# A change to a kernel

A Trainium2 kernel in raw Bass. Each change is traced through the code before it is run; then its result is given, and at the end why.

## The inputs

From the reference program:

~~~python
D_MODEL = 1024
BATCH = 1
SEQ = 1024
DEPTH = 1
SSM_WIDTH = 512
SSM_GROUP = 16
SSM_GROUPS = SSM_WIDTH // SSM_GROUP
SSM_STATE = 64
ATT_HEADS = 8
ATT_HEAD_DIM = 64
ATT_WIDTH = ATT_HEADS * ATT_HEAD_DIM
KV_LATENT = 128
IDX_HEADS = 4
IDX_HEAD_DIM = 64
TOPK_MAX = 256
Q_BLOCK = 128
FFN_HIDDEN = ((-(-8 * D_MODEL // 3) + 255) // 256) * 256
IN_SIZES = (SSM_WIDTH, ATT_WIDTH, KV_LATENT, IDX_HEADS * IDX_HEAD_DIM, IDX_HEAD_DIM, IDX_HEADS, D_MODEL, D_MODEL)
D_IN = sum(IN_SIZES)
EPS = 1e-6
D_A = 512
D_B = 512
N_HEADS = 8
HEAD_DIM = 64
D_C = N_HEADS * HEAD_DIM
CONV_WIDTH = 31
CHUNK = 128
N_GROUPS_B = 4
GROUP_DIM_B = D_B // N_GROUPS_B
N_BRANCHES = 3
SPLIT_SIZES = (N_BRANCHES * D_MODEL, 2 * D_A, D_A, 2 * D_B, D_B, D_C, D_C, D_C, D_C, N_HEADS)
N_IN = N_BRANCHES * D_MODEL + 3 * D_A + 3 * D_B + 4 * D_C + N_HEADS
_first_inputs = second_inputs
_narrow_inputs = second_inputs
_drawn_inputs = setup_inputs
def setup_inputs(seed=0):
    out = dict(first_inputs(seed))
    for name, value in second_inputs(seed + 1).items():
        if name != "x":
            out[name + "_2"] = value
    return out
def setup_inputs(seed=0):
    import zlib
    import numpy as np
    out = dict(_drawn_inputs(seed))
    spreads = {}
    factors = {'norm1_g': 4.098,
     'ssm_a_re': 64.0,
     'ssm_a_im': 42.072,
     'ssm_log_dt': 48.152,
     'ssm_b_re': 58.04,
     'ssm_b_im': 63.072,
     'ssm_c_re': 59.2,
     'ssm_c_im': 58.544,
     'b_ssm_glu': 8.0,
     'kv_norm_g': 7.339,
     'idx_k_norm_g': 8.0,
     'q_norm_g_2': 2.845,
     'k_norm_g_2': 2.746}
    for name, (base, spread) in spreads.items():
        noise = np.random.default_rng([zlib.crc32(name.encode()), seed]).standard_normal(out[name].shape)
        drawn = base * np.exp(spread * noise) if base else spread * noise
        out[name] = jnp.asarray(drawn.astype(out[name].dtype))
    for name, factor in factors.items():
        out[name] = (out[name] * factor).astype(out[name].dtype)
    return out
~~~

## The kernel

This version passes the check below. Parts that the changes do not touch are left out, as marked.

~~~python
import math
from contextlib import ExitStack
# ... lines 3 to 8 stand in the diff
ACT = mybir.ActivationFunctionType
AX = mybir.AxisListType
ds = bass.ds
P = 128
SEQ = 1024
D = 1024
KD = D // P
TT = SEQ // P
HALF = 512
EPS = 1e-6
NEG = -1e30
# ... lines 20 to 25 left out
HEADS, HD = 8, 64
LAT = 128
IDX_HEADS = 4
TOPK = 256
FFN = 2816
FT = FFN // P
IN_XS, IN_Q, IN_GA, IN_GB = 0, 512, 1476, 2500
KI_TILE = 7
D_A = 512
# ... lines 35 to 37 left out
W2_Q, W2_K, W2_V, W2_CZ, W2_F = 6144, 6656, 7168, 7680, 8192
# ... lines 39 to 44 left out
SLOTS, SLOT_CHUNKS = 4, 9
# ... lines 46 to 52 left out
def chained(eng, sem):
    state = {"n": 0, "base": 0}
    def step(ins):
        state["n"] += 1
        ins.then_inc(sem, 1)
        eng.wait_ge(sem, state["base"] + state["n"])
    def enter(i, per):
        state["start"] = state["n"]
        state["base"] = i * per
        state["per"] = per
    def leave(times):
        assert state["n"] - state["start"] == state["per"], state
        state["n"] = state["start"] + state["per"] * times
        state["base"] = 0
    step.enter, step.leave = enter, leave
    return step
def weight_plan():
    one, alone = (1, 1, 1, 1), (1, 2, 3, 4)
    stages = [("mod1", 4, one, 0, alone), ("xs", 1, one, 4, alone),
              ("in2", 2, one, 4, alone), ("ssm_out", 4, (1, 2, 1, 2), 6, (1, 3, 4, 6)),
              ("att_out", 4, one, 4, alone), ("w_out", 2, one, 4, alone), ("ffn_up", 11, one, 4, alone),
              ("ffn_down", 8, one, 1, one), ("a_in", 2, one, 4, alone), ("a_z", 1, one, 4, alone),
# ... lines 75 to 84 stand in the diff
PLAN = weight_plan()
def out_tile_plan():
    counts = [("x_t", 8), ("norm1", 1), ("xs", 4), ("in2", 8), ("c_norm", 1), ("ki_norm", 1), ("idx", 24),
# ... lines 88 to 94 stand in the diff
        n += k
    return plan
TILE = out_tile_plan()
# ... lines 98 to 105 left out
FULL_TILES = TOPK // P
def mask_at(qt):
    return P * qt * (qt + 1) // 2
OUT_OF_REACH = -3.0e38
# ... lines 110 to 112 left out
def build_program(nc, x, c, w_mod, b_mod, norm1_g, w_in, ssm_a_re, ssm_a_im, ssm_log_dt, ssm_b_re, ssm_b_im,
# ... lines 114 to 117 left out
    ctx = ExitStack()
    with ctx:
        def sb(name, shape, dt=F32):
# ... lines 121 to 131 stand in the diff
            sizes = {k: v for k, v in zip(names, shape)}
            return flat.rearrange(f"p ({' '.join(names)}) -> p {' '.join(names)}", **sizes)
        uT = at(0, KD, SEQ)
        ring = at(32, SLOTS, SLOT_CHUNKS, P)
        hT = at(50, KD, SEQ)
# ... lines 137 to 161 left out
        masks = at(164, mask_at(TT))
# ... lines 163 to 172 left out
        attT = at(114, 4, SEQ)
# ... lines 174 to 202 stand in the diff
        cz_s = at(131, 4, SEQ)
# ... lines 204 to 209 stand in the diff
        modT = sb("modT", [P, 48])
        gain1 = sb("gain1", [P, KD])
        cond = sb("cond", [P, KD])
# ... lines 213 to 215 left out
        w_idxT = sb("w_idxT", [P, TT, IDX_HEADS])
        decay_q = sb("decay_q", [P, TT, HEADS])
# ... lines 218 to 224 stand in the diff
        row_sum, row_inv = sb("row_sum", [P, 4]), sb("row_inv", [P, 4])
        def vec(name, k=0):
            if name in A_ROWS:
                r = A_ROWS[name]
            elif name in B_ROWS:
                r = P + B_ROWS[name]
            else:
                r = P + HEAD_ROWS[name]
            return vecT[:, r + k:r + k + 1]
        psT = ctx.enter_context(nc.psum_tensor("psT", [P, 4, HALF], F32))
        psX = ctx.enter_context(nc.psum_tensor("psX", [P, 4, HALF], F32))
        def pair(n):
            return psT[:, 2 * (n % 2):2 * (n % 2) + 2, :].rearrange("p a b -> p (a b)")
        def logits_pair(a):
            return psT[:, 2 * (a % 2):2 * (a % 2) + 2, :].rearrange("p a b -> p (a b)")
        def probs_of(a):
            return probs[a % 4] if a < HEADS * TT else probs2[a % 4]
# ... lines 242 to 247 stand in the diff
        slot_used = sem("slot_used")
        tile_ready = sem("tile_ready")
        tile_out = sem("tile_out")
# ... lines 251 to 272 left out
        idx_masked, masks_ready = sem("idx_masked"), sem("masks_ready")
        stage_free, merged_done = sem("stage_free"), sem("merged_done")
        logits_ready, max_ready, exp_ready, probs_ready = (
            sem("logits_ready"), sem("max_ready"), sem("exp_ready"), sem("probs_ready"))
        pt_ready, pt_out, ov_ready, ov_out = sem("pt_ready"), sem("pt_out"), sem("ov_ready"), sem("ov_out")
        x_back, h_ready, hid_ready, u2_ready = sem("x_back"), sem("h_ready"), sem("hid_ready"), sem("u2_ready")
        x2_ready, hn_ready = sem("x2_ready"), sem("hn_ready")
        down_used, bias_set, merged_free, scaled_free, silu_free = (
            sem("down_used"), sem("bias_set"), sem("merged_free"), sem("scaled_free"), sem("silu_free"))
        x2_spilled, x2_back, w2_in, f_in = sem("x2_spilled"), sem("x2_back"), sem("w2_in"), sem("f_in")
        glu_done, conv_done, centred, ln_done, a_done = (
            sem("glu_done"), sem("conv_done"), sem("centred"), sem("ln_done"), sem("a_done"))
# ... lines 285 to 295 stand in the diff
            for t in range(TT):
                sp.dma_start(x_rows[:, t, :], x[0, t * P:(t + 1) * P, :]).then_inc(x_in[t], 16)
            def columns(w, first, chunks=KD, row=0):
# ... lines 299 to 306 left out
                    sp.wait_ge(tile_ready, TILE[name] + p["tiles"] * i + p["done"][s])
            def stream(name, load):
                p = PLAN[name]
                for s in range(SLOTS):
                    if p["before"]:
                        wait_slot_free(p["before"], s, PLAN[p["before"]]["groups"] - 1)
                    load(s, 0)
                if p["groups"] > 1:
                    with sp.Fori(1, p["groups"]) as i:
                        for s in range(SLOTS):
                            wait_slot_free(name, s, i - 1)
                            load(s, i)
            def consecutive(w, first_column):
                def load(s, i):
                    sp.dma_start(ring[:, s, 0:KD, :], columns(w, first_column + P * (SLOTS * i + s)))\
                        .then_inc(slot_in[s], 16)
                return load
# ... lines 324 to 365 left out
            def att_out_load(s, i):
# ... lines 367 to 369 left out
                else:
                    sp.dma_start(ring[:, s, 0:KD, :], columns(wi, IN_GB + P * m)).then_inc(slot_in[s], 16)
            def ffn_up_load(s, i):
                w = (w_ffn_gate, w_ffn_up)[s % 2][0]
                sp.dma_start(ring[:, s, 0:KD, :], columns(w, P * (2 * i + s // 2))).then_inc(slot_in[s], 16)
            def ffn_down_load(s, i):
# ... lines 376 to 381 stand in the diff
                    return
                turn = 2 * i + s // 2
                first = isinstance(i, int) and turn == 0
                if first:
                    sp.wait_ge(g_ready, 4)
                for k in range(SLOTS):
                    if not first:
                        sp.wait_ge(slot_used, 2 * KD + SLOTS * (turn - 1) + k + 1)
                    sp.dma_start(mod_w[:, k], columns(wm, P * (2 * KD + SLOTS * turn + k))).then_inc(mod_in[k], 16)
            stream("ssm_out", ssm_out_and_mod_load)
            stream("att_out", att_out_load)
# ... lines 393 to 398 stand in the diff
            def a_in_load(s, i):
# ... lines 400 to 410 stand in the diff
            stream("b_v", consecutive(w2, W2_BUV + D_A))
            sp.wait_ge(small_out, 37)
            sp.dma_start(w_f, w2[:, W2_F:W2_F + HEADS].rearrange("(k p) n -> p k n", p=P)).then_inc(f_in, 16)
# ... lines 414 to 420 stand in the diff
                else:
# ... lines 422 to 430 stand in the diff
                sp.wait_ge(tile_out, TILE["w_out2"] + t + 1)
                sp.dma_start(out[0, 2 * P * j:2 * P * (j + 1), HALF * i:HALF * (i + 1)].rearrange("(b p) n -> p b n", p=P),
# ... lines 433 to 436 left out
        def _(pool):
# ... lines 438 to 441 left out
            pool.affine_select(out=ident[:, :], in_=ident[:, :], compare_op=ALU.not_equal, fill=1.0, base=0,
                               pattern=[[-1, P]], channel_multiplier=1).then_inc(consts_set, 1)
# ... lines 444 to 465 left out
            pool.wait_ge(u_ready, KD)
# ... lines 467 to 473 stand in the diff
                if qt >= FULL_TILES:
                    pool.wait_ge(idx_summed, qt - FULL_TILES + 1)
                pool.wait_ge(idx_masked, qt + 1)
                pool.affine_select(out=own, in_=own, compare_op=ALU.is_ge, base=0, pattern=[[-1, P]],
                                   fill=NEG if qt < FULL_TILES else OUT_OF_REACH, channel_multiplier=1)\
# ... lines 479 to 482 left out
            with pool.Fori(0, PLAN["ssm_out"]["groups"]) as i:
                step.enter(i, 2)
                for half in range(2):
# ... lines 486 to 489 left out
                    pool.tensor_tensor(merged[:, ds(m, 1), :], stage[:, 0:1], stage[:, 2:3], ALU.mult)\
# ... lines 491 to 496 stand in the diff
            pool.wait_ge(rows_set, 1)
# ... lines 498 to 517 stand in the diff
            rows = lambda v: v.rearrange("o (r n) -> (o r) n", n=P)
            flat = lambda v: v.rearrange("(r n) -> r n", n=P)
# ... lines 520 to 570 left out
            def square_tiles(name, src, buf, count, rows_=P, after=None):
                for f in range(count):
                    if f >= 2:
                        act.wait_ge(sq_used, SQ_USED[name] + f - 1)
                    if after:
                        act.wait_ge(after[0], after[1] + f + 1)
                    act.activation(buf[0:rows_, f % 2], src[0:rows_, f], ACT.Square).then_inc(sq_ready, 1)
# ... lines 578 to 694 left out
            def scaled_tiles(name, buf, per_group, gate):
                with act.Fori(0, PLAN[name]["groups"]) as i:
                    for k in range(per_group):
# ... lines 698 to 700 left out
                        act.activation(buf[:, k % 2], pair(n), ACT.Copy).then_inc(tile_out, 1)
            act.wait_ge(merged_done, KD)
# ... lines 703 to 709 stand in the diff
                    act.wait_ge(tile_ready, n + 1 + 4 * i)
                    if k % 2 == 0:
                        act.wait_ge(silu_free, 2 * i + k // 2 + 1)
                        act.activation(ffn_s[:, k // 2], pair(n), ACT.Silu).then_inc(tile_out, 1)
# ... lines 714 to 717 left out
            act.wait_ge(hid_ready, FT)
            for m in range(KD):
                n = TILE["ffn_down"] + m
# ... lines 721 to 731 stand in the diff
                    if k % 2 == 0:
                        act.wait_ge(glu_done, 2 * i + k // 2 + 1)
                    act.activation(stage2[:, k], pair(TILE["a_in"] + k), ACT.Sigmoid if k % 2 else ACT.Copy)\
# ... lines 735 to 740 left out
            plain_tiles("a_z", silu_az, ACT.Silu)
            plain_tiles("b_u", bT, ACT.Copy)
            act.wait_ge(glu_done, 2 + 4)
            plain_tiles("b_z", silu_bz, ACT.Silu)
            for j in range(4):
                n = TILE["b_v"] + j
                act.wait_ge(tile_ready, n + 1)
                for b in range(2):
# ... lines 749 to 755 stand in the diff
            act.wait_ge(v_summed, TT)
# ... lines 757 to 762 stand in the diff
            for m in range(4):
                act.wait_ge(ln_done, m + 1)
                act.activation(aT[:, m], aT[:, m], ACT.Silu, bias=vec("conv_norm_b_2", m)).then_inc(a_silu, 1)
# ... lines 766 to 773 left out
            plain_tiles("c_qk", qT, ACT.Copy)
            plain_tiles("c_qk", kT, ACT.Copy, first=4)
# ... lines 776 to 787 left out
            plain_tiles("c_v", v_c.rearrange("p (j b) n -> p j (b n)", b=2), ACT.Copy)
# ... lines 789 to 793 left out
            act.activation(f_abs[0:HEADS], f_pre[0:HEADS], ACT.Abs).then_inc(f_step, 1)
            act.wait_ge(f_step, 1)
            act.activation(f_abs[0:HEADS], f_abs[0:HEADS], ACT.Exp, scale=-1.0).then_inc(f_step, 1)
            act.wait_ge(f_step, 2)
            act.activation(f_log[0:HEADS], f_abs[0:HEADS], ACT.Ln, bias=1.0).then_inc(f_step, 1)
# ... lines 799 to 816 stand in the diff
# ... lines 817 to 819 left out
            act.wait_ge(q_ready, 8)
            side = lambda h: slice(HD * (h % 2), HD * (h % 2) + HD)
            attention(HEADS * TT, lambda h, qt: qT[side(h), h // 2, qt * P:(qt + 1) * P], side, addend)
            plain_tiles("c_z", cz_s, ACT.Silu)
# ... lines 824 to 827 left out
                    act.wait_ge(tile_ready, TILE["merge2"] + part + 1 + 6 * i)
# ... lines 829 to 835 left out
                    act.wait_ge(tile_ready, TILE["merge2"] + part + 1 + 6 * i)
                    act.activation(gate_s[:, part], pair(TILE["merge2"] + part), ACT.Copy).then_inc(tile_out, 1)
# ... lines 838 to 846 left out
        def _(dve):
# ... lines 848 to 944 left out
            def normed(dst, src, gain, rinv, r=slice(0, P)):
                return dve.scalar_tensor_tensor(dst, src, gain, rinv, ALU.mult, ALU.mult)
# ... lines 947 to 1065 left out
            with dve.Fori(0, PLAN["att_out"]["groups"]) as i:
                step.enter(i, 2)
                for half in range(2):
                    dve.wait_ge(tile_out, TILE["att_out"] + 2 * half + 2 + 4 * i)
                    s0, s1 = stage[:, 2 * half:2 * half + 1], stage[:, 2 * half + 1:2 * half + 2]
                    step(dve.tensor_tensor(s0, s0, s1, ALU.mult))
                    m = merged[:, ds(2 * i + half, 1), :]
                    dve.tensor_tensor(m, m, s0, ALU.add).then_inc(merged_free, 1)
# ... lines 1074 to 1083 stand in the diff
            dve.sem_inc(scaled_free, 2)
            dve.wait_ge(x_back, 16)
# ... lines 1086 to 1097 stand in the diff
                    dve.wait_ge(tile_out, TILE["ffn_up"] + 2 * half + 2 + 4 * i)
                    m = hidden[:, ds(2 * i + half, 1), :]
# ... lines 1100 to 1114 stand in the diff
                dve.wait_ge(tile_out, TILE["a_in"] + 2 * m + 2)
                k = 2 * (m % 2)
                dve.tensor_tensor(conv_in[:, m, PAD:], stage2[:, k], stage2[:, k + 1], ALU.mult).then_inc(glu_done, 1)
# ... lines 1118 to 1129 left out
            dve.wait_ge(tile_out, TILE["b_z"] + 4)
# ... lines 1131 to 1133 left out
            dve.wait_ge(tile_out, TILE["b_v"] + 4)
# ... lines 1135 to 1172 left out
                dve.wait_ge(tile_out, TILE["c_z"] + m + 1)
# ... lines 1174 to 1178 left out
                dve.wait_ge(tile_out, TILE["merge2"] + 6 + 6 * i)
# ... lines 1180 to 1188 left out
        def _(pe):
# ... lines 1190 to 1219 left out
            def arrived(name, s, i):
                p = PLAN[name]
                pe.wait_ge(slot_in[s], p["landed"][s] + p["per"][s] * (i + 1))
            def tile(n, parts, signal=True):
                for h in range(2):
                    for k, (w, a) in enumerate(parts):
                        ins = pe.matmul(pair(n)[:, h * HALF:(h + 1) * HALF], w, a[:, h * HALF:(h + 1) * HALF],
                                        start=k == 0, stop=k == len(parts) - 1)
                return ins
# ... lines 1229 to 1404 left out
            with pe.Fori(0, PLAN["att_out"]["groups"]) as i:
                for s in range(SLOTS):
# ... lines 1407 to 1409 left out
                    src, count = (uT, KD) if s % 2 else (attT, 4)
                    tile(n, [(ring[:, s, k, :], src[:, k]) for k in range(count)]).then_inc(tile_ready, 1)
            def tiles_of(name, src):
                with pe.Fori(0, PLAN[name]["groups"]) as i:
                    for s in range(SLOTS):
                        n = TILE[name] + s
                        arrived(name, s, i)
                        pe.wait_ge(tile_out, n - 1 + SLOTS * i)
                        tile(n, [(ring[:, s, k, :], src[:, k]) for k in range(KD)]).then_inc(tile_ready, 1)
# ... lines 1419 to 1426 stand in the diff
                    i = 2 * i2 + twice
                    n = TILE["ffn_down"] + twice
# ... lines 1429 to 1441 left out
            sums("norm4", squares3, KD, ones[:, :])
            pe.wait_ge(w2_in, 32)
# ... lines 1444 to 1463 stand in the diff
            pe.wait_ge(tile_out, n - 1)
            pe.wait_ge(conv_done, 1)
            tile(n, [(ones[:, :], aT[:, m]) for m in range(4)]).then_inc(tile_ready, 1)
# ... lines 1467 to 1469 left out
            for g_ in range(4):
                n = TILE["b_mix"] + g_
                pe.wait_ge(tile_out, n - 1)
                for t in range(TT):
# ... lines 1474 to 1480 stand in the diff
                pe.wait_ge(sq_ready, SQUARE[name] + 1)
                tile(n, [(head_ones[:, :], squares5[:, k % 2])]).then_inc(tile_ready, 1)
# ... lines 1483 to 1529 stand in the diff
                for j in range(4):
                    n = TILE["w_out2"] + 4 * i + j
                    pe.wait_ge(tile_out, n - 1)
                    for b in range(2):
                        t = 2 * j + b
                        bank = psT[:, 2 * (n % 2) + b, :]
# ... lines 1536 to 1541 stand in the diff
                    ins.then_inc(tile_ready, 1)
# ... lines 1543 to 1561 left out
~~~

## The check

Each version is built for the chip and then run in the instruction-level simulator with its race detector on. The run must end, and the outputs must be finite and agree with the reference within bounds. A version can fail by a data race, a semaphore race, a deadlock, NaN or inf, wrong values, a read of memory that it has not written, or a refusal by the build. The simulator fills memory that was never written with NaN and refuses most reads of bytes that still belong to an earlier tile.

## Change 1, to the kernel above

~~~diff
--- before.py
+++ after.py
@@ -3,6 +3,7 @@
 import concourse.bass as bass
 from concourse import mybir
 F32 = mybir.dt.float32
+F32R = mybir.dt.float32r
 BF16 = mybir.dt.bfloat16
 I32 = mybir.dt.int32
 ALU = mybir.AluOpType
@@ -75,10 +76,13 @@
               ("b_u", 1, one, 4, alone), ("b_z", 1, one, 4, alone), ("b_v", 1, one, 4, (4, 4, 4, 4)),
               ("c_qk", 2, one, 4, alone), ("c_v", 1, one, 4, (4, 4, 4, 4)), ("c_z", 1, one, 4, alone),
               ("merge2", 8, (2, 2, 2, 3), 6, (4, 4, 4, 6)), ("w_out2", 2, one, 4, (4, 4, 4, 4))]
-    plan, landed, before = {}, [0] * SLOTS, None
+    splits = dict(ffn_up=4, a_in=4, a_z=4, b_u=4, b_z=4, b_v=4, c_qk=4, c_v=4, c_z=4, merge2=3)
+    plan, landed, before, split = {}, [0] * SLOTS, None, 0
     for name, groups, loads, tiles, done in stages:
         per = [16 * n for n in loads]
-        plan[name] = dict(groups=groups, landed=list(landed), per=per, tiles=tiles, done=done, before=before)
+        plan[name] = dict(groups=groups, landed=list(landed), per=per, tiles=tiles, done=done, before=before,
+                          split=split, splits=splits.get(name, 0))
+        split += splits.get(name, 0) * groups
         landed = [a + p * groups for a, p in zip(landed, per)]
         before = name
     return plan
@@ -88,7 +92,7 @@
               ("ssm_out", 24), ("q_lat", 8), ("att_v", 4), ("att_out", 16), ("w_out", 8),
               ("norm2", 1), ("ffn_up", 44), ("ffn_down", 8), ("norm3", 1), ("norm4", 1), ("a_in", 8), ("a_z", 4),
               ("b_u", 4), ("b_z", 4), ("b_v", 4), ("a_mean", 1), ("a_var", 1), ("b_mix", 4), ("c_qk", 8), ("q_norm0", 1), ("q_norm1", 1), ("q_norm2", 1), ("q_norm3", 1), ("k_norm0", 1), ("k_norm1", 1), ("k_norm2", 1), ("k_norm3", 1), ("c_v", 4),
-              ("forget", 1), ("decay", 8), ("c_z", 4), ("merge2", 48), ("w_out2", 8)]
+              ("forget", 1), ("c_z", 4), ("merge2", 48), ("w_out2", 8)]
     plan, n = {}, 0
     for name, k in counts:
         plan[name] = n
@@ -121,11 +125,13 @@
             return ctx.enter_context(nc.sbuf_tensor(name, shape, dt))
         def sem(name):
             return ctx.enter_context(nc.semaphore(name))
-        arena = sb("arena", [P, 198 * 256])
+        SPLIT_AT = 50
+        arena_low, arena = sb("arena_low", [P, SPLIT_AT * 256]), sb("arena", [P, (198 - SPLIT_AT) * 256])
         w_ukT_buf, w_uv_buf = sb("w_ukT", [P, 4, P]), sb("w_uv_sb", [P, HEADS * HD])
         def at(kib, *shape):
             n = math.prod(shape)
-            flat = arena[:, int(kib * 256):int(kib * 256) + n]
+            whole, first = (arena, int((kib - SPLIT_AT) * 256)) if kib >= SPLIT_AT else (arena_low, int(kib * 256))
+            flat = whole[:, first:first + n]
             names = "abcde"[:len(shape)]
             if len(shape) == 1:
                 return flat
@@ -174,29 +180,31 @@
         merged = at(82, KD, SEQ)
         stage = at(130, 4, SEQ)
         mod_w = at(146, SLOTS, KD, P)
-        squares2, rinv2 = at(138, 2, SEQ), at(146, SEQ)
-        hidden = at(82, FT, SEQ)
+        squares2, rinv2 = at(170, 2, SEQ), at(178, SEQ)
+        hidden = at(50, FT, SEQ)
+        h2T = at(138, KD, SEQ)
         ffn_s = at(170, 2, SEQ)
         squares3, rinv3 = at(82, 2, SEQ), at(90, SEQ)
         conv_in = at(82, 4, PAD + SEQ)
         aT = at(99, 4, SEQ)
         silu_az = at(115, 4, SEQ)
         mean, squares4, rinv4 = at(131, SEQ), at(135, 2, SEQ), at(143, SEQ)
-        stage2 = at(182, 4, SEQ)
+        stage2 = at(131, 4, SEQ)
+        square_out = at(180, D_A)
         bT = at(147, 4, SEQ)
         v_mix = at(163, TT, D_A)
-        silu_bz = at(182, 4, SEQ)
+        silu_bz = at(131, 4, SEQ)
         w_s_rows = at(179, 4, P)
         w_sT, bias_s = w_ukT_buf, w_uv_buf
         mix_s = at(135, 2, SEQ)
         qT = at(82, 4, SEQ)
         kT = at(115, 4, SEQ)
         v_c = at(163, TT, HEADS * HD)
-        rinv_qk = [at(139, SEQ), at(190, SEQ)]
+        rinv_qk = [at(139, SEQ), at(143, SEQ)]
         squares5 = at(131, 2, SEQ)
         w_f = at(179, KD, HEADS)
         f_pre, f_abs, f_log, decay8 = (at(182 + 4 * k, SEQ) for k in range(4))
-        decay_k = at(50, HEADS, SEQ)
+        decay_k = at(41, 2, SEQ)
         probs2 = [at(131 + 4 * k, SEQ) for k in range(4)]
         probsT2 = at(182, 2, TT, P)
         added = at(190, 2, SEQ)
@@ -204,6 +212,18 @@
         merged2 = at(115, KD, SEQ)
         gate_s = at(163, 6, SEQ)
         out_s = at(187, 2, 2, HALF)
+        arena_base = nc.lookup_mls(arena_low).memorylocations[0].addr
+        assert nc.lookup_mls(arena).memorylocations[0].addr == arena_base + SPLIT_AT * 1024
+        def parts_at(name, kib, *shape, dt=F32R):
+            return nc.alloc_sbuf_tensor_at(name, [P, *shape], dt, offset=arena_base + int(kib * 1024))
+        u_raw2, u_raw3 = parts_at("u_raw2", 82, KD, SEQ, dt=F32), parts_at("u_raw3", 94, KD, SEQ, dt=F32)
+        u_hi = parts_at("u_hi", 0, KD, SEQ)
+        u2_lo, u3_lo = parts_at("u2_lo", 138, KD, SEQ), parts_at("u3_lo", 50, KD, SEQ)
+        w_lo = parts_at("w_lo", 32, SLOTS, SLOT_CHUNKS, P)
+        w_hi = parts_at("w_hi", 182, SLOTS, KD, P)
+        w_hi_end = parts_at("w_hi_end", 190, 2, KD, P)
+        w_f_hi = ctx.enter_context(nc.sbuf_tensor("w_f_hi", [P, KD, HEADS], F32R))
+        w_f_lo = ctx.enter_context(nc.sbuf_tensor("w_f_lo", [P, KD, HEADS], F32R))
         ident, ones, head_ones = sb("ident", [P, P]), sb("ones", [P, P]), sb("head_ones", [P, P])
         causal = sb("causal", [P, P])
         vecT = sb("vecT", [P, P + B_COUNT + C_COUNT])
@@ -218,7 +238,6 @@
         v_sum = sb("v_sum", [P, 2 * TT])
         q_gain = sb("q_gain", [P, 1])
         b_f = sb("b_f", [HEADS, 1])
-        head_rows = at(143, HEADS, P)
         cnt = sb("cnt", [P, 6, IDX_TILES])
         bits = sb("bits", [P, 5, IDX_TILES], I32)
         row_max, row_neg = sb("row_max", [P, 4]), sb("row_neg", [P, 4])
@@ -242,6 +261,7 @@
         def probsT_of(a):
             return (probsT if a < HEADS * TT else probsT2)[:, a % 2]
         x_spill = nc.dram_tensor("x_spill", (P, KD * SEQ), F32, kind="Internal").ap()
+        decay_rows = nc.dram_tensor("decay_rows", (HEADS, SEQ), F32, kind="Internal").ap()
         xs_spill = nc.dram_tensor("xs_spill", (SSM_W, SEQ), F32, kind="Internal").ap()
         ys_spill = nc.dram_tensor("ys_spill", (SSM_W, SEQ), F32, kind="Internal").ap()
         slot_in = [sem(f"slot_in{s}") for s in range(SLOTS)]
@@ -285,11 +305,15 @@
         a_silu = sem("a_silu")
         ws_ready, v_summed, v_ready, mix_free, b_done = (
             sem("ws_ready"), sem("v_summed"), sem("v_ready"), sem("mix_free"), sem("b_done"))
-        q_ready, f_step, f_ready, decay_ready, rows_set = (
-            sem("q_ready"), sem("f_step"), sem("f_ready"), sem("decay_ready"), sem("rows_set"))
+        q_ready, f_step, f_ready, decay_stored, rows_set = (
+            sem("q_ready"), sem("f_step"), sem("f_ready"), sem("decay_stored"), sem("rows_set"))
         added_in, added_ready, c_done = sem("added_in"), sem("added_ready"), sem("c_done")
         gates_free, bias2_set, m2_done = sem("gates_free"), sem("bias2_set"), sem("m2_done")
         out_stored = [sem(f"out_stored{k}") for k in range(2)]
+        split_ready = sem("split_ready")
+        h_spilled, h_back, raw_ready, hi_ready, f_split = (
+            sem("h_spilled"), sem("h_back"), sem("raw_ready"), sem("hi_ready"), sem("f_split"))
+        decay_in = [sem(f"decay_in{k}") for k in range(2)]
         block = ctx.enter_context(nc.Block())
         @block.sync
         def _(sp):
@@ -376,6 +400,9 @@
                 sp.dma_start(ring[:, s, 0:DOWN_CHUNKS[s], :],
                              columns(w_ffn_down[0], P * i, DOWN_CHUNKS[s], P * sum(DOWN_CHUNKS[:s])))\
                     .then_inc(slot_in[s], 16)
+                if isinstance(i, int) and s == SLOTS - 1:
+                    sp.wait_ge(tile_ready, TILE["ffn_up"] + 4 * PLAN["ffn_up"]["groups"])
+                    sp.dma_start(h2T.rearrange("p a b -> p (a b)"), x_spill).then_inc(h_back, 16)
             def ssm_out_and_mod_load(s, i):
                 ssm_out_load(s, i)
                 if s % 2 == 0:
@@ -393,6 +420,8 @@
             sp.wait_ge(tile_ready, TILE["att_v"] + 4)
             sp.dma_start(hT.rearrange("p a b -> p (a b)"), x_spill).then_inc(x_back, 16)
             stream("w_out", consecutive(w_out[0], 0))
+            sp.wait_ge(h_ready, KD)
+            sp.dma_start(x_spill, hT.rearrange("p a b -> p (a b)")).then_inc(h_spilled, 16)
             stream("ffn_up", ffn_up_load)
             stream("ffn_down", ffn_down_load)
             w2 = w_in_2[0]
@@ -400,11 +429,10 @@
                 sp.dma_start(ring[:, s, 0:KD, :], columns(w2, W2_AIN + D_A * (s % 2) + P * (2 * i + s // 2)))\
                     .then_inc(slot_in[s], 16)
             sp.wait_ge(x2_ready, KD)
+            sp.dma_start(x_spill, h2T.rearrange("p a b -> p (a b)")).then_inc(x2_spilled, 16)
             sp.dma_start(w_s_rows, w_s_2[0].rearrange("g t s -> t g s")).then_inc(w2_in, 16)
             sp.dma_start(bias_s[:, :], b_s_2[0].rearrange("g t -> (g t)").partition_broadcast(P)).then_inc(w2_in, 16)
             stream("a_in", a_in_load)
-            sp.wait_ge(hn_ready, KD)
-            sp.dma_start(x_spill, hT.rearrange("p a b -> p (a b)")).then_inc(x2_spilled, 16)
             stream("a_z", consecutive(w2, W2_AZ))
             stream("b_u", consecutive(w2, W2_BUV))
             stream("b_z", consecutive(w2, W2_BZ))
@@ -414,7 +442,19 @@
             sp.dma_start(b_f[:, :], b_f_2.rearrange("o h -> h o")).then_inc(f_in, 16)
             stream("c_qk", consecutive(w2, W2_Q))
             stream("c_v", consecutive(w2, W2_V))
-            stream("c_z", consecutive(w2, W2_CZ))
+            sp.wait_ge(f_ready, 1)
+            sp.dma_start(decay_rows, decay8[0:HEADS, :]).then_inc(decay_stored, 16)
+            sp.wait_ge(decay_stored, 16)
+            sp.wait_ge(tile_ready, TILE["c_v"] + 4)
+            for h in range(HEADS):
+                if h >= 2:
+                    sp.wait_ge(added_in, TT * (h - 1))
+                sp.dma_start(decay_k[:, h % 2], decay_rows[h, :].partition_broadcast(P)).then_inc(decay_in[h % 2], 16)
+            def c_z_load(s, i):
+                if s == 2:
+                    sp.wait_ge(added_in, HEADS * TT)
+                consecutive(w2, W2_CZ)(s, i)
+            stream("c_z", c_z_load)
             def merge2_load(s, i):
                 if s < 3:
                     sp.dma_start(ring[:, s, 0:KD, :], columns(w2, W2_GATE + D * s + P * i)).then_inc(slot_in[s], 16)
@@ -422,9 +462,9 @@
                     sp.dma_start(ring[:, s, 0:4, :], columns(w_a_2[0], P * i, 4)).then_inc(slot_in[s], 16)
                     sp.dma_start(ring[:, s, 4:8, :], columns(w_b_2[0], P * i, 4)).then_inc(slot_in[s], 16)
                 sp.dma_start(ring[:, s, 8:9, :], columns(w_c_2[0], P * i, 1, P * s)).then_inc(slot_in[s], 16)
-            sp.wait_ge(max_ready, 2 * HEADS * TT)
+            stream("merge2", merge2_load)
+            sp.wait_ge(tile_ready, TILE["merge2"] + 6 * (PLAN["merge2"]["groups"] - 1) + 3)
             sp.dma_start(hT.rearrange("p a b -> p (a b)"), x_spill).then_inc(x2_back, 16)
-            stream("merge2", merge2_load)
             stream("w_out2", consecutive(w_out_2[0], 0))
             for t in range(8):
                 i, j = divmod(t, 4)
@@ -467,7 +507,7 @@
             pool.memset(Dm[:, :, :], 0.0).then_inc(d_zeroed, 1)
             pool.wait_ge(scanned, 1)
             pool.wait_ge(d_zeroed, 1)
-            pool.memset(arena[:, 164 * 256:164 * 256 + mask_at(FULL_TILES)], 0.0).then_inc(idx_masked, 1)
+            pool.memset(masks[:, 0:mask_at(FULL_TILES)], 0.0).then_inc(idx_masked, 1)
             pool.wait_ge(idx_masked, 1)
             for qt in range(TT):
                 own = masks[:, mask_at(qt) + P * qt:mask_at(qt) + P * (qt + 1)]
@@ -491,6 +531,32 @@
                         .then_inc(stage_free, 1)
                     pool.wait_ge(stage_free, m + 2)
                 step.leave(PLAN["ssm_out"]["groups"])
+            pool.wait_ge(stage_free, KD + 1)
+            every_one = ones[:, :].unsqueeze(1).broadcast_to([P, KD, P])
+            def split(name, s, i, used, buf=None):
+                high = w_hi[:, s] if buf is None else w_hi_end[:, buf]
+                p = PLAN[name]
+                pool.wait_ge(slot_in[s], p["landed"][s] + p["per"][s] * (i + 1))
+                pool.wait_ge(tile_ready, used)
+                step(pool.tensor_tensor(high, ring[:, s, 0:KD, :], every_one, ALU.mult))
+                step(pool.tensor_tensor(w_lo[:, s, 0:KD, :], ring[:, s, 0:KD, :], high.bitcast(F32), ALU.subtract))
+                pool.sem_inc(split_ready, 1)
+            def split_groups(name, first_used, start=0):
+                groups = PLAN[name]["groups"]
+                if start == 0:
+                    for s in range(SLOTS):
+                        split(name, s, 0, first_used(s))
+                if groups > 1:
+                    with pool.Fori(1, groups) as i:
+                        step.enter(i - 1, 2 * SLOTS)
+                        for s in range(SLOTS):
+                            split(name, s, i, TILE[name] + s + 1 + SLOTS * (i - 1))
+                        step.leave(groups - 1)
+            def after(name):
+                return lambda s: TILE[name] + SLOTS * (PLAN[name]["groups"] - 1) + s + 1
+            split_groups("ffn_up", lambda s: TILE["att_out"] + 16)
+            for s in range(SLOTS):
+                split("a_in", s, 0, after("ffn_up")(s))
             pool.wait_ge(hn_ready, KD)
             pool.memset(conv_in[:, :, 0:PAD], 0.0).then_inc(rows_set, 1)
             pool.wait_ge(small_out, 37)
@@ -498,20 +564,36 @@
             pool.affine_select(out=w_sT[:, :, :], in_=w_sT[:, :, :], compare_op=ALU.is_ge, fill=0.0, base=0,
                                pattern=[[0, 4], [1, P]], channel_multiplier=-1).then_inc(ws_ready, 1)
             pool.wait_ge(ws_ready, 1)
-            pool.wait_ge(a_done, 4)
-            step(pool.memset(head_rows[0:HEADS], 1.0))
-            pool.affine_select(out=head_rows[0:HEADS], in_=head_rows[0:HEADS], compare_op=ALU.is_equal, fill=0.0,
-                               base=0, pattern=[[1, HEADS], [0, P]], channel_multiplier=-1).then_inc(rows_set, 1)
+            split_groups("a_in", None, start=1)
+            split_groups("a_z", after("a_in"))
+            split_groups("b_u", after("a_z"))
+            split_groups("b_z", after("b_u"))
+            split_groups("b_v", after("b_z"))
+            split_groups("c_qk", lambda s: TILE["b_v"] + 4)
+            pool.wait_ge(f_in, 32)
+            step(pool.tensor_copy(w_f_hi[:, :, :], w_f))
+            pool.tensor_tensor(w_f_lo[:, :, :], w_f, w_f_hi[:, :, :].bitcast(F32), ALU.subtract).then_inc(f_split, 1)
+            pool.wait_ge(f_split, 1)
+            split_groups("c_v", after("c_qk"))
             for a in range(HEADS * TT):
                 qt = a % TT
                 own = added[:, a % 2, P * qt:P * (qt + 1)]
                 pool.wait_ge(added_in, a + 1)
                 if a > 0:
                     pool.wait_ge(added_ready, a)
-                else:
-                    pool.wait_ge(rows_set, 2)
                 pool.affine_select(out=own, in_=own, compare_op=ALU.is_ge, fill=NEG, base=0, pattern=[[-1, P]],
                                    channel_multiplier=1).then_inc(added_ready, 1)
+            pool.wait_ge(added_ready, HEADS * TT)
+            pool.wait_ge(max_ready, 2 * HEADS * TT)
+            for s in range(SLOTS):
+                split("c_z", s, 0, TILE["c_z"] + s - 1 if s >= 2 else TILE["forget"] + 1, s % 2)
+            for s, used in enumerate((TILE["c_z"] + 3, TILE["c_z"] + 4, TILE["merge2"] + 1)):
+                split("merge2", s, 0, used, s % 2)
+            with pool.Fori(1, PLAN["merge2"]["groups"]) as i:
+                step.enter(i - 1, 2 * 3)
+                for s, used in enumerate((3, 2, 7)):
+                    split("merge2", s, i, TILE["merge2"] + used + 6 * (i - 1), s % 2)
+                step.leave(PLAN["merge2"]["groups"] - 1)
         @block.scalar
         def _(act):
             step = chained(act, act_step)
@@ -703,7 +785,11 @@
             scaled_tiles("w_out", stage, 4, 16)
             square_tiles("norm2", hT, squares2, KD, after=(h_ready, 0))
             std("norm2", rinv2, D)
-            act.wait_ge(u2_ready, 2)
+            for f in range(KD):
+                act.wait_ge(raw_ready, f + 1)
+                act.activation(u_hi[:, f], u_raw2[:, f], ACT.Identity, bias=modT[:, 24 + f:25 + f]).then_inc(hi_ready, 1)
+            act.wait_ge(u2_ready, KD)
+            act.wait_ge(h_spilled, 16)
             with act.Fori(0, PLAN["ffn_up"]["groups"]) as i:
                 for k in range(4):
                     n = TILE["ffn_up"] + k
@@ -721,11 +807,15 @@
                 act.wait_ge(tile_ready, n + 1)
                 act.wait_ge(scaled_free, m + 1 + SCALED["ffn_down"])
                 act.activation(ffn_s[:, m % 2], pair(n), ACT.Copy).then_inc(tile_out, 1)
-            square_tiles("norm3", hT, squares3, KD, after=(h_ready, KD))
+            square_tiles("norm3", h2T, squares3, KD, after=(h_ready, KD))
             std("norm3", rinv3, D)
-            square_tiles("norm4", hT, squares3, KD, after=(x2_ready, 0))
+            square_tiles("norm4", h2T, squares3, KD, after=(x2_ready, 0))
             std("norm4", rinv3, D)
+            for f in range(KD):
+                act.wait_ge(raw_ready, KD + f + 1)
+                act.activation(u_hi[:, f], u_raw3[:, f], ACT.Copy).then_inc(hi_ready, 1)
             small_bank(36, w_sT[:, :, :].rearrange("p a b -> p (a b)"), psX[:, 0, :])
+            act.wait_ge(x2_spilled, 16)
             with act.Fori(0, PLAN["a_in"]["groups"]) as i:
                 for k in range(4):
                     act.wait_ge(tile_ready, TILE["a_in"] + k + 1 + 4 * i)
@@ -749,7 +839,7 @@
                     t = 2 * j + b
                     if j > 0 or b > 0:
                         act.wait_ge(v_summed, t)
-                    act.activation(squares4[:, 0, 0:D_A], psT[:, 2 * (n % 2) + b, :], ACT.Square,
+                    act.activation(square_out, psT[:, 2 * (n % 2) + b, :], ACT.Square,
                                    accum_out=v_sum[:, t:t + 1]).then_inc(v_summed, 1)
                 act.activation(v_mix[:, 2 * j:2 * j + 2, :].rearrange("p a b -> p (a b)"), pair(n), ACT.Copy)\
                     .then_inc(tile_out, 1)
@@ -757,6 +847,7 @@
             act.activation(v_sum[:, TT:2 * TT], v_sum[:, 0:TT], ACT.Sqrt, bias=eps_t[:, 0:1], scale=1.0 / D_A)\
                 .then_inc(v_summed, 1)
             act.wait_ge(tile_ready, TILE["a_mean"] + 1)
+            act.wait_ge(v_ready, 1)
             act.activation(mean, pair(TILE["a_mean"]), ACT.Copy, scale=1.0 / D_A).then_inc(tile_out, 1)
             square_tiles("a_var", aT, squares4, 4, after=(centred, 0))
             std("a_var", rinv4, D_A)
@@ -799,18 +890,14 @@
             act.wait_ge(small_ready, 38)
             act.activation(decay_q[:, :, :].rearrange("p a b -> p (a b)"), psX[:, 1, 0:TT * HEADS], ACT.Copy)\
                 .then_inc(small_out, 1)
-            act.wait_ge(x2_spilled, 16)
-            for h in range(HEADS):
-                n = TILE["decay"] + h
-                act.wait_ge(tile_ready, n + 1)
-                act.activation(decay_k[:, h], pair(n), ACT.Copy).then_inc(tile_out, 1)
             act.wait_ge(small_out, 38)
-            act.wait_ge(tile_out, TILE["decay"] + HEADS)
             def add_for(a):
                 h, qt = divmod(a, TT)
                 if a >= 2:
                     act.wait_ge(max_ready, HEADS * TT + a - 1)
-                act.activation(added[:, a % 2, 0:P * (qt + 1)], decay_k[:, h, 0:P * (qt + 1)], ACT.Identity,
+                if qt == 0:
+                    act.wait_ge(decay_in[h % 2], 16 * (h // 2 + 1))
+                act.activation(added[:, a % 2, 0:P * (qt + 1)], decay_k[:, h % 2, 0:P * (qt + 1)], ACT.Identity,
                                bias=decay_q[:, qt, h:h + 1], scale=-1.0).then_inc(added_in, 1)
             def addend(a, h, qt):
                 if a == HEADS * TT:
@@ -1074,10 +1161,10 @@
                     dve.wait_ge(merged_free, 2 * i + half + 3)
                 step.leave(PLAN["att_out"]["groups"])
             dve.sem_inc(merged_done, KD)
-            def add_scaled(name, buf, gate, count):
+            def add_scaled(name, buf, gate, count, h=hT):
                 for m in range(count):
                     dve.wait_ge(tile_out, TILE[name] + m + 1)
-                    dve.scalar_tensor_tensor(hT[:, m], buf[:, m % 2], modT[:, gate + m:gate + m + 1], hT[:, m],
+                    dve.scalar_tensor_tensor(h[:, m], buf[:, m % 2], modT[:, gate + m:gate + m + 1], h[:, m],
                                              ALU.mult, ALU.add).then_inc(h_ready, 1)
                     dve.wait_ge(h_ready, m + 1 + (0 if name == "w_out" else KD))
                     dve.sem_inc(scaled_free, 1)
@@ -1086,12 +1173,20 @@
             add_scaled("w_out", stage, 16, KD)
             dve.wait_ge(tile_out, TILE["norm2"] + 1)
             step(dve.reciprocal(rinv2, rinv2))
+            def low_of_u2(f):
+                dve.wait_ge(hi_ready, f + 1)
+                dve.scalar_tensor_tensor(u2_lo[:, f], u_raw2[:, f], modT[:, 24 + f:25 + f], u_hi[:, f].bitcast(F32),
+                                         ALU.add, ALU.subtract).then_inc(u2_ready, 1)
+            def low_of_u3(f):
+                dve.wait_ge(hi_ready, KD + f + 1)
+                dve.tensor_tensor(u3_lo[:, f], u_raw3[:, f], u_hi[:, f].bitcast(F32), ALU.subtract).then_inc(hn_ready, 1)
             g = vecT[:, A_ROWS["norm2_g"]:A_ROWS["norm2_g"] + KD]
             step(dve.scalar_tensor_tensor(gain1[:, :], modT[:, 32:40], 1.0, g, ALU.add, ALU.mult))
             for f in range(KD):
-                step(normed(uT[:, f], hT[:, f], gain1[:, f:f + 1], rinv2))
-            for f in range(KD):
-                dve.tensor_scalar(uT[:, f], uT[:, f], modT[:, 24 + f:25 + f], None, ALU.add).then_inc(u2_ready, 1)
+                normed(u_raw2[:, f], hT[:, f], gain1[:, f:f + 1], rinv2).then_inc(raw_ready, 1)
+                if f >= 1:
+                    low_of_u2(f - 1)
+            low_of_u2(KD - 1)
             dve.sem_inc(silu_free, 2)
             with dve.Fori(0, PLAN["ffn_up"]["groups"]) as i:
                 for half in range(2):
@@ -1100,15 +1195,19 @@
                     dve.tensor_tensor(m, m, ffn_s[:, half:half + 1], ALU.mult).then_inc(hid_ready, 1)
                     dve.wait_ge(hid_ready, 2 * i + half + 1)
                     dve.sem_inc(silu_free, 1)
-            add_scaled("ffn_down", ffn_s, 40, KD)
+            dve.wait_ge(h_back, 16)
+            add_scaled("ffn_down", ffn_s, 40, KD, h2T)
             dve.wait_ge(tile_out, TILE["norm3"] + 1)
             step(dve.reciprocal(rinv3, rinv3))
             for f in range(KD):
-                normed(hT[:, f], hT[:, f], vec("final_g", f), rinv3).then_inc(x2_ready, 1)
+                normed(h2T[:, f], h2T[:, f], vec("final_g", f), rinv3).then_inc(x2_ready, 1)
             dve.wait_ge(tile_out, TILE["norm4"] + 1)
             step(dve.reciprocal(rinv3, rinv3))
             for f in range(KD):
-                normed(uT[:, f], hT[:, f], vec("norm_g_2", f), rinv3).then_inc(hn_ready, 1)
+                normed(u_raw3[:, f], h2T[:, f], vec("norm_g_2", f), rinv3).then_inc(raw_ready, 1)
+                if f >= 1:
+                    low_of_u3(f - 1)
+            low_of_u3(KD - 1)
             dve.wait_ge(rows_set, 1)
             dve.sem_inc(glu_done, 2)
             for m in range(4):
@@ -1419,8 +1518,30 @@
             pe.wait_ge(merged_done, KD)
             tiles_of("w_out", merged)
             sums("norm2", squares2, KD, ones[:, :])
-            pe.wait_ge(u2_ready, KD)
-            tiles_of("ffn_up", uT)
+            def split_tile(n, weights, lows, u_lo, wait=None):
+                for k in range(KD):
+                    if wait:
+                        pe.wait_ge(wait, k + 1)
+                    for h in range(2):
+                        bank, cols = pair(n)[:, h * HALF:(h + 1) * HALF], slice(h * HALF, (h + 1) * HALF)
+                        pe.matmul(bank, weights[:, k, :], u_hi[:, k, cols], start=k == 0, stop=False)
+                        pe.matmul(bank, weights[:, k, :], u_lo[:, k, cols], start=False, stop=False)
+                        ins = pe.matmul(bank, lows[:, k, :], u_hi[:, k, cols], start=False, stop=k == KD - 1)
+                return ins
+            def split_tiles_of(name, u_lo, ready=None, end=False):
+                def one(s, i, wait=None):
+                    n = TILE[name] + s
+                    pe.wait_ge(split_ready, PLAN[name]["split"] + s + 1 + SLOTS * i)
+                    pe.wait_ge(tile_out, n - 1 + SLOTS * i)
+                    high = w_hi_end[:, s % 2] if end else w_hi[:, s]
+                    split_tile(n, high, w_lo[:, s], u_lo, wait).then_inc(tile_ready, 1)
+                for s in range(SLOTS):
+                    one(s, 0, ready if s == 0 else None)
+                if PLAN[name]["groups"] > 1:
+                    with pe.Fori(1, PLAN[name]["groups"]) as i:
+                        for s in range(SLOTS):
+                            one(s, i)
+            split_tiles_of("ffn_up", u2_lo, u2_ready)
             pe.wait_ge(hid_ready, FT)
             with pe.Fori(0, PLAN["ffn_down"]["groups"] // 2) as i2:
                 for twice in range(2):
@@ -1444,20 +1565,21 @@
             for g_ in range(4):
                 ins = pe.transpose(psX[:, 0, g_ * P:(g_ + 1) * P], w_s_rows[:, g_, :], ident[:, :])
             ins.then_inc(small_ready, 1)
-            pe.wait_ge(hn_ready, KD)
-            for name in ("a_in", "a_z", "b_u", "b_z"):
-                tiles_of(name, uT)
+            split_tiles_of("a_in", u3_lo, hn_ready)
+            for name in ("a_z", "b_u", "b_z"):
+                split_tiles_of(name, u3_lo)
             def by_tokens(name):
-                for s in range(SLOTS):
-                    arrived(name, s, 0)
+                pe.wait_ge(split_ready, PLAN[name]["split"] + SLOTS)
                 for j in range(4):
                     n = TILE[name] + j
                     pe.wait_ge(tile_out, n - 1)
                     for b in range(2):
                         t = 2 * j + b
+                        bank, cols = psT[:, 2 * (n % 2) + b, :].rearrange("p (a b) -> p a b", a=SLOTS), slice(t * P, (t + 1) * P)
                         for k in range(KD):
-                            ins = pe.matmul(psT[:, 2 * (n % 2) + b, :].rearrange("p (a b) -> p a b", a=SLOTS),
-                                            uT[:, k, t * P:(t + 1) * P], ring[:, :, k, :], start=k == 0, stop=k == KD - 1)
+                            pe.matmul(bank, u_hi[:, k, cols], w_hi[:, :, k, :], start=k == 0, stop=False)
+                            pe.matmul(bank, u_hi[:, k, cols], w_lo[:, :, k, :], start=False, stop=False)
+                            ins = pe.matmul(bank, u3_lo[:, k, cols], w_hi[:, :, k, :], start=False, stop=k == KD - 1)
                     ins.then_inc(tile_ready, 1)
             by_tokens("b_v")
             n = TILE["a_mean"]
@@ -1474,7 +1596,7 @@
                     ins = pe.matmul(pair(n)[:, t * P:(t + 1) * P], v_mix[:, t, g_ * P:(g_ + 1) * P], w_sT[:, g_, :],
                                     start=True, stop=True)
                 ins.then_inc(tile_ready, 1)
-            tiles_of("c_qk", uT)
+            split_tiles_of("c_qk", u3_lo)
             for k, name in enumerate(QK_NORMS):
                 n = TILE[name]
                 pe.wait_ge(tile_out, n - 1)
@@ -1483,47 +1605,46 @@
             by_tokens("c_v")
             n = TILE["forget"]
             pe.wait_ge(tile_out, n - 1)
-            pe.wait_ge(f_in, 32)
+            pe.wait_ge(f_split, 1)
             for half in range(2):
                 for k in range(KD):
-                    ins = pe.matmul(pair(n)[0:HEADS, half * HALF:(half + 1) * HALF], w_f[:, k, :],
-                                    uT[:, k, half * HALF:(half + 1) * HALF], start=k == 0, stop=k == KD - 1)
+                    bank, cols = pair(n)[0:HEADS, half * HALF:(half + 1) * HALF], slice(half * HALF, (half + 1) * HALF)
+                    pe.matmul(bank, w_f_hi[:, k, :], u_hi[:, k, cols], start=k == 0, stop=False)
+                    pe.matmul(bank, w_f_hi[:, k, :], u3_lo[:, k, cols], start=False, stop=False)
+                    ins = pe.matmul(bank, w_f_lo[:, k, :], u_hi[:, k, cols], start=False, stop=k == KD - 1)
             ins.then_inc(tile_ready, 1)
             pe.wait_ge(f_ready, 1)
             for t in range(TT):
                 ins = pe.transpose(psX[:, 1, t * HEADS:(t + 1) * HEADS], decay8[0:HEADS, t * P:(t + 1) * P],
                                    ident[0:HEADS, 0:HEADS])
             ins.then_inc(small_ready, 1)
-            pe.wait_ge(rows_set, 2)
-            for h in range(HEADS):
-                n = TILE["decay"] + h
-                pe.wait_ge(tile_out, n - 1)
-                tile(n, [(head_rows[0:HEADS, h, :], decay8[0:HEADS])]).then_inc(tile_ready, 1)
-            pe.wait_ge(tile_out, TILE["decay"] + HEADS)
+            pe.wait_ge(tile_out, TILE["forget"] + 1)
             pe.wait_ge(small_out, 38)
             pe.wait_ge(q_ready, 8)
             side = lambda h: slice(HD * (h % 2), HD * (h % 2) + HD)
             attention(HEADS * TT, lambda h, qt: qT[side(h), h // 2, qt * P:(qt + 1) * P], lambda h: kT[side(h), h // 2],
                       lambda h, kt: v_c[:, kt, h * HD:(h + 1) * HD], side)
             pe.wait_ge(max_ready, 2 * HEADS * TT)
-            tiles_of("c_z", uT)
+            split_tiles_of("c_z", u3_lo, end=True)
             pe.wait_ge(c_done, 4)
             with pe.Fori(0, PLAN["merge2"]["groups"]) as i:
                 for part in range(6):
                     n = TILE["merge2"] + part
-                    if part < 4:
+                    if part < 3:
+                        pe.wait_ge(split_ready, PLAN["merge2"]["split"] + part + 1 + 3 * i)
+                    elif part == 3:
                         arrived("merge2", part, i)
                     pe.wait_ge(tile_out, n - 1 + 6 * i)
                     if part < 3:
-                        parts = [(ring[:, part, k, :], uT[:, k]) for k in range(KD)]
-                    elif part == 3:
+                        split_tile(n, w_hi_end[:, part % 2], w_lo[:, part], u3_lo).then_inc(tile_ready, 1)
+                        continue
+                    if part == 3:
                         parts = [(ring[:, k, KD, :], qT[:, k]) for k in range(4)]
                     else:
                         src = (aT, bT)[part - 4]
                         parts = [(ring[:, 3, 4 * (part - 4) + k, :], src[:, k]) for k in range(4)]
                     tile(n, parts).then_inc(tile_ready, 1)
             pe.wait_ge(m2_done, KD)
-            pe.wait_ge(x2_back, 16)
             for i in range(PLAN["w_out2"]["groups"]):
                 for s in range(SLOTS):
                     arrived("w_out2", s, i)
@@ -1536,6 +1657,8 @@
                         for k in range(KD):
                             pe.matmul(bank.rearrange("p (a b) -> p a b", a=SLOTS), merged2[:, k, t * P:(t + 1) * P],
                                       ring[:, :, k, :], start=k == 0, stop=False)
+                        if i == 0 and t == 0:
+                            pe.wait_ge(x2_back, 16)
                         for q in range(SLOTS):
                             ins = pe.matmul(bank[:, q * P:(q + 1) * P], hT[:, SLOTS * i + q, t * P:(t + 1) * P],
                                             ident[:, :], start=False, stop=q == SLOTS - 1)
~~~

### Trace

1. Hunks in order.
 - `F32R` is named. `weight_plan` gains `split` and `splits`. The eight `decay` tiles leave `TILE`.
 - The arena is cut at 50 KiB into `arena_low` and `arena`. Moved: squares2, rinv2, hidden, stage2, silu_bz, rinv_qk[1], decay_k. New: h2T, square_out, and aliases by address (u_raw2/3, u_hi, u2_lo, u3_lo, w_lo, w_hi, w_hi_end), plus w_f_hi and w_f_lo.
 - SP: spill and reload of h, spill of x2 moved up, decay rows through DRAM, `c_z_load`, x2_back moved after merge2.
 - Pool: weight splits; head_rows removed. ACT: u_hi. DVE: the low parts. PE: three-term products, and x2_back waited late.

2. Does `at` still address the same bytes? `ring` is 4·9·128·4 = 18 KiB, 32 to 50, ending exactly at the cut. uT is 0 to 32, and `decay_k` 41 to 49. The assert ties `arena` to `arena_base + SPLIT_AT * 1024`, so the aliases match. Tensors in left-out lines that might straddle 50 cannot be checked.

3. The split on Pool: `high = ring * 1`, then `w_lo = ring - high` over the same bytes as ring. It is an elementwise overwrite at identical addresses, and `step` waits after each. The operands are SBUF, so Pool may take them. `high` reaches the subtract bitcast to F32. PE then reads F32R only from tensors written as F32R.

4. Do the `split_ready` counts agree? Bases: ffn_up 0, a_in 44, a_z 52, b_u 56, b_z 60, b_v 64, c_qk 68, c_v 76, c_z 80, merge2 84. Pool runs them in that order. PE for ffn_up i=10, s=3 waits 0+3+1+40 = 44, the last increment of that stage. merge2 i=7, part 2 waits 84+3+21 = 108, and Pool's total is 84+24. `step.enter(i - 1, 2 * SLOTS)` with `leave(groups - 1)` counts 8 per trip, which `split` makes.

5. May w_hi be overwritten while PE reads it? ffn_up i≥1 waits `TILE + s + 1 + 4(i-1)`, the same slot's previous tile. b_v reads all four slots by tokens, and c_qk waits b_v+4. c_v waits each slot's last c_qk tile.
 - w_hi_end has two buffers. c_z s=2 waits c_z+1, the end of tile 0. merge2's first three wait c_z+3, c_z+4 and merge2+1. Later trips wait +3, +2 and +7: part 2, part 1, and this trip's part 0. Each is the last reader of that buffer.

6. Is 182 to 198 free while w_hi lives there? stage2, silu_bz and rinv_qk[1] moved out. f_pre to decay8 are written after the forget tile, behind c_v on PE. `added` (190 to 198) meets w_hi_end only after `pool.wait_ge(max_ready, 2 * HEADS * TT)`, the count by which add_for also reuses it. The first split waits att_out+16, behind the first attention. out_s (187 to 195) is written after w_out2 tiles, behind merge2.

7. norm2. u_raw2 (82 to 114) covers merged; h_ready 8 already implies the w_out tiles were finished. ACT waits raw_ready f+1 and writes u_hi; DVE waits hi_ready f+1 and writes u2_lo (138 to 170). Stage's used halves are 130 to 138, and mod_w is done. DVE issues raw f before low f-1, so neither engine waits in a cycle: f=0 raw, f=1 raw, low 0, finally low 7. PE's per-k u2_ready also covers u_hi, because DVE waited for it.

8. hidden at 50 to 138 covers hT and u_raw2. `act.wait_ge(u2_ready, KD)` and `act.wait_ge(h_spilled, 16)` precede ACT's ffn_up loop, and DVE's multiply waits tile_out. The spill overwrites x_spill after h_ready 8, and DVE reached that only past x_back. h_back enters 138 to 170, where u2_lo is, after all 44 ffn_up tiles. `isinstance(i, int)` holds for the first group, so it is issued once. DVE waits h_back 16 before adding. No ffn_up tile depends on it, so SP does not block its own supply.

9. norm3 and norm4. squares3 (82) is written after ACT has taken all eight ffn_down tiles, so PE has left hidden. u_raw3 (94 to 126) and u3_lo (50 to 82) then lie on dead hidden. The x2 spill follows x2_ready 8. stage2 (131 to 147) overlaps h2T, closed by `act.wait_ge(x2_spilled, 16)` for the DMA and by the a_in tile's hn_ready for DVE. conv_in's memset waits hn_ready 8.

10. Can Pool and PE lock at a_in? Pool splits group 0, then waits hn_ready and small_out 37. ACT's small_bank(36) needs only PE's transposes, which stand before a_in. Group 1's load needs group 0's tiles, whose splits are already done; glu_done needs rows_set 1, set before group 1. No cycle.

11. silu_bz at 131 to 147 shares bytes with mean, squares4 and rinv4. Act waits glu_done 6 before silu_bz, so stage2 is consumed. The scratch square output went to square_out (180 to 182), clear of w_f (179 to 179.25) and v_mix. `act.wait_ge(v_ready, 1)` now guards mean. The DVE lines that read silu_bz and raise v_ready are left out; the printed order of waits (b_z, then b_v) puts the multiply first, and the VectorE queue is strict FIFO per the Trainium skill's PSUM page. If centred preceded v_ready there, a lock would follow, but the printed waits do not show that.

12. Decay. SP waits f_ready, stores decay8, waits 16, then waits c_v+4 because decay_k lies on ring slots 2 and 3. For h=2 it waits added_in 8, for h=7 added_in 48: heads 0 to 5 used. ACT waits `16 * (h // 2 + 1)`, at h=7 64 on semaphore 1. Only one load per semaphore is in flight, as the skill's DMA page demands. c_z slots 0 and 1 end at 41; slot 2 waits added_in 64, and slot 3 follows on SP. added[1] covers decay8, but add_for first waits decay_in (store finished) and small_out 38 (transposes read).

13. Among the removed waits: rows_set 2 went with head_rows, PE's tile_out wait behind the decay tiles became `TILE["forget"] + 1`, and ACT's was dropped. Dropping eight tiles keeps pair parity. x2_back waits merge2+45, the last read of u3_lo, before hT is filled; PE waits x2_back before its first identity product.

14. PSUM: `split_tile` interleaves two banks, one group each, starting only on the first product. The forget rows 0 to 7 likewise use one bank per half. The Trainium skill page on PSUM asks that the first matmul of a group clear the bits, and that holds.

15. Precision: hi·hi + hi·lo + lo·hi drops only lo·lo. Space grows by 512 bytes, in w_f_hi and w_f_lo; the full total cannot be formed. What else F32R demands of operands, the Trainium skill does not say.

16. No fault follows from the printed lines. The riskiest access is silu_bz over mean, closed by `act.wait_ge(v_ready, 1)`. Remaining doubt lies in left-out DVE order, space and F32R rules. Forecast: the version should pass.

Verdict before the run: it passes the check (chance of passing: 75 in 100).

### Result

The version passed the check.

## Why change 1 passed

A near version read memory that it had not written, or went out of bounds:

~~~text
RuntimeError: Attempt to read data for sbuf tensor ring_whole_49 (id: 10) accessed memory that's potentially conflicting with
  - arena (line 125, 
~~~

From that version to this one (the hunks that bear on the fault; 5 others are left out):

~~~diff
--- before.py
+++ after.py
@@ -509,5 +508,5 @@
             pool.wait_ge(scanned, 1)
             pool.wait_ge(d_zeroed, 1)
-            pool.memset(arena[:, 164 * 256:164 * 256 + mask_at(FULL_TILES)], 0.0).then_inc(idx_masked, 1)
+            pool.memset(masks[:, 0:mask_at(FULL_TILES)], 0.0).then_inc(idx_masked, 1)
             pool.wait_ge(idx_masked, 1)
             for qt in range(TT):
@@ -540,6 +539,6 @@
                 pool.wait_ge(slot_in[s], p["landed"][s] + p["per"][s] * (i + 1))
                 pool.wait_ge(tile_ready, used)
-                step(pool.tensor_tensor(high, ring_whole[:, s, 0:KD, :], every_one, ALU.mult))
-                step(pool.tensor_tensor(w_lo[:, s, 0:KD, :], ring_whole[:, s, 0:KD, :], high.bitcast(F32), ALU.subtract))
+                step(pool.tensor_tensor(high, ring[:, s, 0:KD, :], every_one, ALU.mult))
+                step(pool.tensor_tensor(w_lo[:, s, 0:KD, :], ring[:, s, 0:KD, :], high.bitcast(F32), ALU.subtract))
                 pool.sem_inc(split_ready, 1)
             def split_groups(name, first_used, start=0):
@@ -789,5 +788,5 @@
             for f in range(KD):
                 act.wait_ge(raw_ready, f + 1)
-                act.activation(u_hi[:, f], u2_whole[:, f], ACT.Identity, bias=modT[:, 24 + f:25 + f]).then_inc(hi_ready, 1)
+                act.activation(u_hi[:, f], u_raw2[:, f], ACT.Identity, bias=modT[:, 24 + f:25 + f]).then_inc(hi_ready, 1)
             act.wait_ge(u2_ready, KD)
             act.wait_ge(h_spilled, 16)
~~~

The delicate place is the set of tensors laid over the arena by address through `nc.alloc_sbuf_tensor_at`. The near version read the ring through such an alias: DMA filled `ring`, a view of `arena`, while Pool read `ring_whole[:, s, 0:KD, :]`. The simulator refused that read of `ring_whole_49` because its bytes potentially conflict with `arena`.

The rule comes from the message: for most reads, bytes read under one tensor's name must not stand as another tensor's data. In this version every split reads under the name that was written. Pool reads `ring[:, s, 0:KD, :]`, which the DMA wrote. `u_raw2` and `u_raw3` are address tensors that DVE's `normed(...)` writes and ACT and DVE read; the printed hunk shows ACT reading `u_raw2` where the near version read `u2_whole`. `u_hi`, the low parts and the `w_hi` tensors are likewise written and read under one name.

The same edit cuts the arena at `SPLIT_AT = 50`, with an assert that both pieces are adjacent. What the cut alone contributes is not shown: the cut message does not say whether whole-tensor or byte overlap counts, and no run separates it from the renaming. The masks memset follows the new base as `masks[:, 0:mask_at(FULL_TILES)]`.

On a chip. No chip run of this version is shown, and a pass in the simulator leaves that open.

The trace in hindsight. The forecast was right, but the trace never followed which tensor name writes and reads each aliased byte range; step 2 checked only addresses, and step 3 applied the name test only to F32R. Its other closings cover real risks: slot reuse in steps 5 and 6, h reload in step 8, decay buffers in step 12. Step 16 named silu_bz over mean as riskiest; the near run points to the aliases instead. Step 15's "Space grows by 512 bytes" is right, counted per partition: each of `w_f_hi` and `w_f_lo` holds 8·8·4 = 256 bytes, 512 together. Steps 11 and 2 rested partly on left-out lines. The pass settles space, F32R operands and the DVE order for this check only.

To carry over. When tensors are laid over an arena by address, check for each read that the bytes were last written under the same tensor name, as well as that the addresses and waits agree.
